# A change to a kernel

A Trainium2 kernel in raw Bass. Each change is traced through the code before it is run; then its result is given, and at the end why.

## The inputs

From the reference program:

~~~python
D_MODEL = 1024
BATCH = 1
SEQ = 512
DEPTH = 1
HEAD_DIM = 64
NSA_HEADS = 6
NSA_KV_HEADS = 2
NSA_GROUP = NSA_HEADS // NSA_KV_HEADS
CMP_BLOCK = 32
CMP_STRIDE = 16
CMP_HIDDEN = 256
SLC_BLOCK = 64
SLC_TOPN = 8
WIN = 512
NSA_QB = 64
FORCE_SCORE = 1e9
DIL_PAIRS = ((128, 1), (512, 4), (2048, 16))
DIL_HPG = 2
DIL_HEADS = DIL_HPG * len(DIL_PAIRS)
DIL_QB = 128
HG_HEADS = 4
HG_DIM = 64
HG_CHUNK = 64
LB_TINY = 1e-30
D_FF = 4 * D_MODEL
PLE_DIM = 256
EPS = 1e-6
NEG = -1e30
NSA_Q_W = NSA_HEADS * HEAD_DIM
NSA_KV_W = NSA_KV_HEADS * HEAD_DIM
DIL_W = DIL_HEADS * HEAD_DIM
HG_W = HG_HEADS * HG_DIM
IN_WIDTHS = (NSA_Q_W,) + (NSA_KV_W,) * 6 + (3 * NSA_HEADS,) + (DIL_W,) * 3 + (HG_W,) * 4
IN_TOTAL = sum(IN_WIDTHS)
MIX_W = NSA_Q_W + DIL_W + HG_W
kernel_name = 'hybrid_nsa_dilated_hgrn2_parallel'
_drawn_inputs = setup_inputs
def setup_inputs(seed: int = 0) -> dict:
    key = jax.random.key(seed)
    ks = jax.random.split(key, 18)
    f32 = jnp.float32
    def nrm(k, shape, fan_in):
        return jax.random.normal(k, shape, f32) * (fan_in ** -0.5)
    def gain(k, shape):
        return 1.0 + 0.05 * jax.random.normal(k, shape, f32)
    return {
        'x': jax.random.normal(ks[0], (BATCH, SEQ, D_MODEL), f32),
        'p': jax.random.normal(ks[1], (DEPTH, BATCH, SEQ, PLE_DIM), f32),
        'w_in': nrm(ks[2], (DEPTH, D_MODEL, IN_TOTAL), D_MODEL),
        'w_out': nrm(ks[3], (DEPTH, MIX_W, D_MODEL), MIX_W),
        'cmp_pos': 0.02 * jax.random.normal(ks[4], (DEPTH, 2, CMP_BLOCK, HEAD_DIM), f32),
        'cmp_w1': nrm(ks[5], (DEPTH, 2, CMP_BLOCK * HEAD_DIM, CMP_HIDDEN), CMP_BLOCK * HEAD_DIM),
        'cmp_w2': nrm(ks[6], (DEPTH, 2, CMP_HIDDEN, HEAD_DIM), CMP_HIDDEN),
        'hg_lb': 0.1 * jax.random.normal(ks[7], (DEPTH, HG_W), f32),
        'g_pre_mix': gain(ks[8], (DEPTH, D_MODEL)),
        'g_post_mix': gain(ks[9], (DEPTH, D_MODEL)),
        'g_pre_mlp': gain(ks[10], (DEPTH, D_MODEL)),
        'g_post_mlp': gain(ks[11], (DEPTH, D_MODEL)),
        'w_up': nrm(ks[12], (DEPTH, D_MODEL, D_FF), D_MODEL),
        'w_down': nrm(ks[13], (DEPTH, D_FF, D_MODEL), D_FF),
        'g_ple': gain(ks[14], (DEPTH, D_MODEL)),
        'w_ple_gate': nrm(ks[15], (DEPTH, D_MODEL, D_MODEL), D_MODEL),
        'w_ple_proj': nrm(ks[16], (DEPTH, PLE_DIM, D_MODEL), PLE_DIM),
    }
def setup_inputs(seed=0):
    import zlib
    import numpy as np
    out = dict(_drawn_inputs(seed))
    spreads = {}
    factors = {'cmp_pos': 6.727, 'g_ple': 23.925}
    for name, (base, spread) in spreads.items():
        noise = np.random.default_rng([zlib.crc32(name.encode()), seed]).standard_normal(out[name].shape)
        drawn = base * np.exp(spread * noise) if base else spread * noise
        out[name] = jnp.asarray(drawn.astype(out[name].dtype))
    for name, factor in factors.items():
        out[name] = (out[name] * factor).astype(out[name].dtype)
    return out
~~~

## The kernel

This version passes the check below. Parts that the changes do not touch are left out, as marked.

~~~python
import concourse.bass as bass
from concourse import mybir
from contextlib import ExitStack
import numpy as np
P = 128
SEQ, DM, DFF, PLE = 512, 1024, 4096, 256
TT = SEQ // P
KT = DM // P
HD = 64
NH, NKV, NG = 6, 2, 3
CB, CS, NC, NCP = 32, 16, 31, 32
CC = 4 * NC + 2
# ... lines 13 to 77 left out
def build(nc, xn, xt, wst, gpre, gvec, gpost, pos, w2, ctab, lmask, eye, out):
# ... lines 79 to 81 left out
    with ctx:
# ... lines 83 to 96 left out
        at = [0]
        def take(n):
            a = at[0]
            at[0] += n
            assert at[0] <= AW, at[0]
            return a
        def view(a, n):
            return arena[:, a:a + n]
        tab = view(take(TB_W), TB_W)
        aT = take(11 * SEQ)
        T = view(aT, 11 * SEQ).rearrange("p (j t) -> p j t", t=SEQ)
        Q0, KS, KW, DQ0, DK0 = 0, 3, 4, 5, 8
        V = view(take(5 * SEQ), 5 * SEQ).rearrange("p (v j e) -> p v j e", v=5, e=P)
        VS, VW, DV0 = 0, 1, 2
        HG = view(take(1024), 1024).rearrange("p (j t) -> p j t", j=2)
        gates = view(take(72), 72)
        small = view(take(272), 272)
        kcT = view(take(NCP), NCP)
        vcR = view(take(128), 128).rearrange("p (k e) -> p k e", k=NKV)
        w2s = view(take(256), 256).rearrange("p (b j e) -> p b j e", b=2, j=2)
        aX = take(9728)
        HQ = view(aX, 1024).rearrange("p (j t) -> p j t", j=2)
        HF = view(aX + 1024, 1024).rearrange("p (j t) -> p j t", j=2)
        HI = view(aX + 2048, 1024).rearrange("p (i c) -> p i c", i=TT)
        tA, tB, tC, tD = (view(aX + 3072 + 1024 * n, 1024) for n in range(4))
        AD = view(aX + 7168, 1024).rearrange("p (h n t) -> p h n t", h=2, t=HGC)
        KKT = tC.rearrange("p (i c) -> p i c", i=TT)
        ST = tC.rearrange("p (j c e) -> p j c e", j=2, c=8)
        DX = HF
        SQ, RS = tA.rearrange("p (j t) -> p j t", j=2), tC.rearrange("p (j t) -> p j t", j=2)
        PT = view(aX, 8192).rearrange("p (a k j t) -> p a k j t", a=2, k=NKV, j=TT)
        SR = view(aX + 8192, SRD * NKV * SEQ).rearrange("p (a n) -> p a n", a=SRD * NKV)
        halves = view(aX + 8192, 2 * NC)
        CSR = view(aX + 7168, 1024).rearrange("p (k t) -> p k t", k=NKV)
        PCT = HG.rearrange("p j t -> p (j t)").rearrange("p (k t) -> p k t", k=NKV)
        VN = HG.rearrange("p j t -> p (j t)").rearrange("p (t v e) -> p t v e", t=TT, v=2)
        DPT = view(aX, 4096).rearrange("p (h i n) -> p h i n", h=2, i=TT)
        XT = view(aX, 4096).rearrange("p (k t) -> p k t", t=SEQ)
        XN = view(aT, 4096).rearrange("p (i n) -> p i n", i=TT)
        all1 = view(aT + 4096, P)
        sqs = view(aX + 4096, 2048).rearrange("p (a n) -> p a n", a=2)
        diag0 = view(aX + 6144, 512).rearrange("p (t n) -> p t n", t=TT)
        aC = aT + DQ0 * SEQ
        KCV = view(aC, 1024).rearrange("p (b t) -> p b t", b=2)
        KD = view(aC + 1024, 1024).rearrange("p (b a u) -> p b a u", b=2, a=2)
        CTS = [u[:, :, :].rearrange("p a t -> p (a t)")[:, 0:16 * CC].rearrange("p (m c) -> p m c", c=CC)
               for u in (Uhi, Ulo)]
        CA = view(aC + 2048, 1024).rearrange("p (b k u) -> p b k u", b=2, k=NKV)
        def cmp_parts(b):
            for mh in range(2):
                yield (8 * mh, CA[:, b].rearrange("p k (m n) -> p m k n", m=8)[:, :, :, mh:mh + NC])
# ... lines 148 to 153 stand in the diff
        CHa = aC + 2816
        CH = view(CHa, 248).rearrange("p (b j n) -> p b j n", b=2, j=2)
        masks = view(take(7 * HGC), 7 * HGC).bitcast(i32).rearrange("p (l t) -> p l t", t=HGC)
        at[0] = max(at[0], aX + 8192 + SRD * NKV * SEQ)
        ones = view(take(P), P)
        PR = view(TB_NSA, 4096).rearrange("p (i n) -> p i n", i=TT)
        assert TB_NSA + 4096 <= TB_W
        at[0] = TB_W
        H = view(take(4096), 4096).rearrange("p (i n) -> p i n", i=TT)
        Y = view(take(4096), 4096).rearrange("p (i n) -> p i n", i=TT)
        EX = view(take(3072), 3072).rearrange("p (m j n) -> p m j n", m=3, j=2)
        aU = take(4096)
        aR = take(3 * PAN)
        U = view(aU, 4096).rearrange("p (k t) -> p k t", t=SEQ)
        TMP = view(0, 1024).rearrange("p (k t) -> p k t", k=4)
        ACC = {1: Y[:, 0:2, 0:512], 3: Y[:, 0:2, 512:1024], 2: Y[:, 2:4, 0:512], 6: Y[:, 2:4, 512:1024],
               4: EX[:, 0], 5: EX[:, 1], 7: EX[:, 2]}
        SLOT = [raw[:, 0, :], raw[:, 1, :]] + [view(aR + PAN * n, PAN) for n in range(3)]
        gain0 = view(aU, 1024)
        squares0 = view(aU + 2048, 2048).rearrange("p (a n) -> p a n", a=4)
        gain1 = view(0, 1024)
        LATE_AT = (2, 3, 4, 0)
        YG = view(aR, 4096).rearrange("p (i n) -> p i n", i=TT)
        squares = view(aR + 4096, 2048).rearrange("p (a n) -> p a n", a=4)
        Gsig = EX.rearrange("p m j n -> p (m j n)")[:, 0:2048].rearrange("p (a n) -> p a n", a=4)
        ident_s = sb("ident_s", [P, P], fp32)
        gpre_s = sb("gpre_s", [P, KT], fp32)
        gvec_s = sb("gvec_s", [P, 2, KT], fp32)
        pos_s = sb("pos_s", [P, 2, 16], fp32)
        st = sb("st", [P, 64], fp32)
        ident = ident_s[:, :]
        ss_a, bias_a, rs_y, rs_h, ss_h = (st[:, o:o + 8] for o in (0, 8, 16, 24, 48))
        eps, warm = st[:, 56:57], st[:, 57:58]
        rs_sq = st[:, 32:36]
        ntab = tab[:, TB_NSA:TB_NSA + NH * SEQ].rearrange("p (h n) -> p h n", h=NH)
        d0tab = tab[:, TB_D0:TB_D0 + 512].rearrange("p (h n) -> p h n", h=2)
        d12tab = tab[:, TB_D12:TB_D12 + 4 * D12W].rearrange("p (h g n) -> p h g n", h=2, g=2)
        ctb = tab[:, TB_CMP:TB_CMP + 768].rearrange("p (k n) -> p k n", k=NKV)
        rst = V[:, 4, :, :].rearrange("p j e -> p (j e)")
        R = tab[:, TB_RST:TB_RST + SEQ]
        mneg = small[:, 0:64]
        den = small[:, 64:128]
        rden = small[:, 128:192]
        cst = small[:, 192:216]
        csum = small[:, 216:240]
        dec = small[:, 240:256]
        blk = small[:, 256:272]
        raw_in = [sem("raw_in0"), sem("raw_in1")]
# ... lines 202 to 253 left out
        kd_done = sem("kd_done")
# ... lines 255 to 263 left out
        hg_mm = sem("hg_mm")
# ... lines 265 to 272 left out
        st_ev = sem("st_ev")
        ad_mm = sem("ad_mm")
# ... lines 275 to 334 left out
        def t_job(g, c, dst, scale=1.0):
            jobs.append((g, "T", c, P, None, dst, scale))
        def far_job(g, c, dst, scale=1.0):
            jobs.append((g, "F", c, P, None, dst, scale))
        def b_job(g, w, t, parts):
            jobs.append((g, "B", 0, w, t, parts, 1.0))
        def h_job(g, b):
            jobs.append((g, "H", 0, b, None, CHN[0:CC, b, :], 1.0))
        def q_job(g, c, j):
            t_job(g, c, T[:, Q0 + j, :], -HD ** -0.5)
        for j in range(2):
            t_job(0, j * P, HF[:, j, :])
        for j in range(2):
            t_job(1, j * P, HQ[:, j, :])
        for b in range(2):
            t_job(2, b * P, KCV[:, b, :])
        for t in range(TT):
            b_job(4, 402, t, [(0, 256, HI[:, t, :]), (256, P, V[:, VS, t, :]), (384, 18, gates[:, 18 * t:18 * t + 18])])
        for j in range(2):
            t_job(5, j * P, HG[:, j, :])
        q_job(6, 1024, 0)
        t_job(7, 1024, T[:, KS, :])
        q_job(8, 1024, 1)
        h_job(9, 0)
        q_job(9, 1024, 2)
        t_job(10, 1024, T[:, KW, :])
        jobs.append((11, "Q", 1024, P, None, T[:, DQ0, :], -HD ** -0.5))
        far_job(12, 1024, T[:, DQ0 + 1, :], -HD ** -0.5)
        h_job(13, 1)
        far_job(13, 1024, T[:, DQ0 + 2, :], -HD ** -0.5)
        BANK = (0, 1, 2, 3, 0, 1, 2, 3, 0, 1, 2, 3, 1, 2, 3, 0, 1, 2, 3, 1, 0, 2)
        for t in range(TT):
            jobs.append((14, "V", 0, 512, t, (V[:, VW:DV0 + 1, t, :], VN[:, t, :, :]), 1.0))
        for j in range(2):
            (far_job if j else t_job)(16, j * P, T[:, DK0 + j, :])
        far_job(G_PT, 0, T[:, DK0 + 2, :])
        panel_jobs = {g: [n for n, j in enumerate(jobs) if j[0] == g] for g in range(N_IN)}
        SPREAD = panel_jobs[14] + panel_jobs[16] + panel_jobs[17]
        H_JOB = [n for n, j in enumerate(jobs) if j[1] == "H"]
        H_PANELS = range(6, 14)
        NARROW = (*H_PANELS, G_PT)
        def job_bank(n):
            return PB[BANK[n]]
        def bank_free(n):
            return max([m for m in range(n) if BANK[m] == BANK[n]], default=None)
        def scaled(n):
            return jobs[n][1] in ("T", "Q", "F")
        def evac_of(n):
            count = sum(1 for m in range(n + 1) if scaled(m) == scaled(n))
            return (row_evac if scaled(n) else job_evac), count
        def last_scaled(n):
            return max(m for m in range(n) if scaled(m))
# ... lines 387 to 393 stand in the diff
            steps.append(("gemm", g))
            if g == 2:
# ... lines 396 to 403 stand in the diff
                steps.append(("state_mm",))
            if g == 10:
                steps.append(("hg_values",))
            if g == 0:
                steps.append(("decay_clip",))
                steps.append(("split", 2))
            if g == 3:
                steps.append(("cmp_im2col",))
            if g == 4:
                steps.append(("cmp_split",))
            if 0 < g < 13 and g != 2:
                steps.append(("split", g + 2))
            if g == 11:
# ... lines 417 to 424 stand in the diff
                steps.append(("state_decay",))
        steps += [("hidden_gate",), ("nsa",)]
        PAIRS = (3, 14)
        def last_use(g):
            if g in PAIRS:
                return half_done, PAIRS.index(g) + 1
            if g < G_PT:
                return job_done, jobs_by[g]
            if g < G_OUT:
                return y_mm, 7
            if g < G_MLP:
                c = g - G_OUT
                return (half_done, 3 + c // 2) if c % 2 == 0 else (y_mm, 7 + 2 * c + 2)
            if g < G_GATE:
                c = g - G_MLP
                return ((dn_mm, 4), (dn_mm, 8), (f_mm, 8 * PAIRED + 6), (f_mm, 8 * PAIRED + 8))[c]
# ... lines 441 to 447 stand in the diff
        units = [(g, b, i) for g in range(NG) for b in range(2) for i in (3, 0, 2, 1)]
        NU, N_ROWS = len(units), NKV * len(units)
        NA = NU + TT
        TRB, OB, FB = (4, 5), 6, 7
        V_STEPS = (4,) * 8
        T_FROM = 8
        P_FROM = 21
        C_SCORES, C_TURN = 3, 11
        SPLIT_AT = {0: 15, 6: 16, 9: 17, 17: G_PLE}
        OUT_FIRST = (3, 0, 1, 2)
        HALVED = (1, 3, 4, 5, 15, 16, 17, G_PLE)
        PRODUCTS = ((3, 0), (3, 1), (0, 0), (0, 1), (1, 0), (1, 1), (2, 0))
        LATE = (2, 512)
        def products_at(u):
            return [u - P_FROM] if 0 <= u - P_FROM < len(PRODUCTS) else []
        def tile_of(u):
            return units[u][2] if u < NU else u - NU
        V_JOBS, T_JOBS = panel_jobs[14], panel_jobs[16] + panel_jobs[17]
        v_steps = [(n, k) for n in V_JOBS for k in range(KT)]
        fill_of = [v_steps[sum(V_STEPS[:u]):sum(V_STEPS[:u + 1])] for u in range(NU)]
        for m, n in enumerate(T_JOBS):
            for q in range(4):
                fill_of[T_FROM + 4 * m + q] = [(n, 2 * q), (n, 2 * q + 1)]
        def spread_ended(u):
            return [n for n, k in fill_of[u] if k == KT - 1] if u < NU else []
        def pieces(u):
            if NU + 2 <= u < NA:
                return [(5, 2 * (u - NU - 2)), (5, 2 * (u - NU - 2) + 1)]
            n = u - 6
            return [(n // TT, n % TT)] if 0 <= n < 5 * TT else []
        QB = PB[4:] + PB[:4]
        DOB = (0, 1, 2)
        ENDS = [(n % TT, slice(n // TT * 512, (n // TT + 1) * 512), QB[n][:, :]) for n in range(7)]
        ENDS += [(3, slice(512 + 256 * a, 768 + 256 * a), QB[(7, 0)[a]][:, 0:256]) for a in range(2)]
        ORDER = (3, 6, 2, 1, 5, 4, 7)
        SUMS = (6, 2, 1, 5, 7)
        uses = []
        for q in range(PAIRED):
            p = q - 1
            uses += [(q, "u0")] + [(p, 5)] * (q > 0) + [(q, "u1")] + [(p, 4)] * (q > 0) + [(q, "u2")]
            uses += [(p, 7)] * (q > 0) + [(q, "u3"), (q, 3), (q, 6), (q, 2), (q, 1)]
        uses += [(PAIRED, "u0"), (PAIRED - 1, 5), (PAIRED, "u1"), (PAIRED - 1, 4), (PAIRED - 1, 7)]
        USE = {key: n for n, key in enumerate(uses)}
        IN_HALVES = [(q, name) for q, name in uses if name in (6, 2, 1) or name == "u0" and q]
        M_AT = {(q, i): 7 * q + n for q in range(PAIRED) for n, i in enumerate(ORDER)}
        SLOTS = [dict(P=0, Q=2, R=3, S=1, T=4)]
        for q in range(PAIRED):
            a = SLOTS[q]
            SLOTS.append(dict(P=a["T"], Q=a["S"], R=a["Q"], S=a["R"], T=a["P"]))
# ... lines 497 to 539 left out
        def _(sp):
# ... lines 541 to 560 left out
            for g in range(2, G_OUT + 4):
# ... lines 562 to 568 left out
                if g == 4:
                    for b in range(2):
                        sp.wait_ge(kd_done, b + 1)
# ... lines 572 to 621 left out
        def _(pool):
# ... lines 623 to 640 left out
            for b in range(2):
                nc.gpsimd.tensor_copy(KD[:, b].rearrange("p a (m n) -> p a m n", m=8),
                                      KCV[:, b].rearrange("p (n m a) -> p a m n", m=8, a=2)).then_inc(kd_done, 1)
# ... lines 644 to 647 left out
        def _(act):
# ... lines 649 to 685 left out
            for step in steps:
# ... lines 687 to 721 left out
                    else:
                        hi(step[1])
                elif step[0] == "gemm":
                    if step[1] == 0:
                        act.wait_ge(r_mm, 1)
                        nc.scalar.activation(R, PB[4][:, :], ACT.Copy).then_inc(r_done, 1)
                    for n in panel_jobs[step[1]]:
                        _, kind, _, w, tiles, dst, scale = jobs[n]
                        if scaled(n):
                            continue
                        act.wait_ge(job_done, n + 1)
                        src = job_bank(n)[:, :]
                        if kind == "B":
                            for c, cw, part in dst:
                                ins = nc.scalar.activation(part, src[:, c:c + cw], ACT.Copy, scale=rs_h[:, tiles:tiles + 1])
                            ins.then_inc(job_evac, 1)
                            continue
                        nc.scalar.activation(dst, src[0:CC, 0:256], ACT.Copy).then_inc(job_evac, 1)
                elif step[0] == "decay":
                    act.wait_ge(hx, 1)
                    nc.scalar.activation(tB, tA, ACT.Exp, scale=-1.0).then_inc(hy, 1)
                    act.wait_ge(hx, 2)
                    link(nc.scalar.activation(tA, tA, ACT.Exp))
                    nc.scalar.activation(tA, tA, ACT.Ln, bias=1.0).then_inc(hy, 1)
                    act.wait_ge(hy, 1)
                    nc.scalar.activation(tD, tB, ACT.Ln, bias=1.0).then_inc(hy, 1)
                    act.wait_ge(hx, 3)
                    hf = HF.rearrange("p j t -> p (j t)")
                    nc.scalar.activation(hf, hf, ACT.Sigmoid, scale=-1.0).then_inc(hy, 1)
                elif step[0] == "level_start":
                    act.wait_ge(arg_done, 1)
                    nc.scalar.activation(tA, tA, ACT.Exp).then_inc(dec_done, 1)
                elif step[0] == "level":
                    act.wait_ge(arg_done, step[1])
                    nc.scalar.activation(tA, tA, ACT.Exp).then_inc(dec_done, 1)
                elif step[0] == "cmp_split":
                    act.wait_ge(small_in, 48)
                    for b in range(2):
                        act.wait_ge(cmp_in[b], 4 * 16)
                        for m, src in cmp_parts(b):
                            nc.scalar.activation(cmp_columns(b, m, 0), src, ACT.Copy).then_inc(ct_hi, 1)
                        nc.scalar.activation(CTS[b][:, :, 4 * NC], pos_s[:, b, :], ACT.Copy).then_inc(ct_hi, 1)
                elif step[0] == "state_decay":
                    act.wait_ge(arg_done, STATE)
                    nc.scalar.activation(tA, tA, ACT.Exp).then_inc(dec_done, 1)
                    nc.scalar.activation(tB, tB, ACT.Exp).then_inc(dec_done, 1)
                    nc.scalar.activation(dec, blk, ACT.Exp).then_inc(dec_done, 1)
                elif step[0] == "gates":
# ... lines 770 to 775 stand in the diff
                    act.wait_ge(chT_mm, 1)
                    nc.scalar.activation(CHS, PB[OB][:, 0:248], ACT.Sigmoid).then_inc(gate_sig, 1)
                elif step[0] == "state_turn":
                    for a in range(2):
                        act.wait_ge(kt_mm, a + 1)
                        nc.scalar.activation(KKT[:, 2 * a:2 * a + 2, :], PB[6 + a][:, :].rearrange("p (i c) -> p i c", i=2),
                                             ACT.Copy).then_inc(kt_ev, 1)
                    act.wait_ge(qk_done, STATE + 1)
                    for j in range(2):
                        nc.scalar.activation(DX[:, j, :].rearrange("p (e c) -> p e c", c=8),
                                             dec[:, 8 * j:8 * j + 8].unsqueeze(1).broadcast_to([P, HD, 8]),
                                             ACT.Copy).then_inc(dx_done, 1)
                elif step[0] == "state_mm":
                    act.wait_ge(ps_mm, 1)
                    for cp in range(2):
                        nc.scalar.activation(tA.rearrange("p (n a) -> p n a", a=2)[:, :, cp], PB[4 + cp][:, :],
                                             ACT.Copy).then_inc(ps_ev, 1)
                elif step[0] == "hg_values":
                    act.wait_ge(hg_mm, 7)
                    for j in range(2):
                        act.wait_ge(st_done, j + 1)
                        nc.scalar.activation(ST[:, j], tD[:, j * SEQ:(j + 1) * SEQ].rearrange("p (e c) -> p c e", c=8),
                                             ACT.Copy).then_inc(st_ev, 1)
                    act.wait_ge(hgo_mm, 1)
                    for cp in range(2):
                        nc.scalar.activation(tA.rearrange("p (n a u) -> p n a u", a=2, u=HGC)[:, :, cp, :],
                                             PB[4 + cp][:, :].rearrange("p (n u) -> p n u", u=HGC),
                                             ACT.Square).then_inc(hgo_sq, 1)
                elif step[0] == "hg_norm":
                    for j in range(2):
                        act.wait_ge(ms_mm, j + 1)
                        link(nc.scalar.activation(RS[:, j, :], PB[6 + j][:, :], ACT.Ln, bias=eps))
                    nc.scalar.activation(tC, tC, ACT.Exp, scale=-0.5).then_inc(rs_done, 1)
                elif step[0] == "nsa":
                    def t_copy(u):
                        i, a = tile_of(u), (u // TT) % 2
                        if u % TT == 0 and u >= 2 * TT:
                            act.wait_ge(pv_done, u // TT - 1)
                        if u >= NU:
                            lo_i = P if i == 0 else 0
                            for k in range(NKV):
                                act.wait_ge(t_mm, NKV * u + k + 1)
                                nc.scalar.activation(DPT[:, k, i, lo_i:512], PB[TRB[k]][:, lo_i:512], ACT.Copy).then_inc(t_ev, 1)
                            return
                        for k in range(NKV):
                            act.wait_ge(t_mm, NKV * u + k + 1)
                            nc.scalar.activation(PT[:, a, k, 0:i + 1, i * P:(i + 1) * P],
# ... lines 823 to 844 left out
                    for u in range(NA + 2):
# ... lines 846 to 880 left out
                        if u == 3:
                            for j in range(2):
                                act.wait_ge(oh_done, 1)
                                nc.scalar.activation(Uhi[:, 3 + j, :], tD[:, j * SEQ:(j + 1) * SEQ],
# ... lines 885 to 1059 left out
        def _(dve):
# ... lines 1061 to 1105 left out
                if count > 1:
                    dve.wait_ge(wsum, 5 * q + count - 1)
                elif q:
                    dve.wait_ge(use_lo, USE[q - 1, 7] + 1)
                else:
                    dve.wait_ge(lo_done, G_OUT + 4)
                if count in (3, 4):
                    dve.wait_ge(use_lo, USE[q, 3 if count == 3 else 2] + 1)
                V2.tensor_tensor(at_slot(q, into), at_slot(q, one), at_slot(q, other), op).then_inc(wsum, 1)
            def left_sum(q, i):
                n = 5 * q + SUMS.index(i)
                dve.wait_ge(f_sq, 8 * q + (4 if i == 6 else 8))
                if n:
                    dve.wait_ge(usum, n)
                if i == 6 and q:
                    dve.wait_ge(op_lo, 2 * M_AT[q - 1, 1] + 2)
                elif i in (1, 5):
                    dve.wait_ge(op_lo, 2 * M_AT[q, 6 if i == 1 else 3] + 2)
                into, one, other, op = {6: (TMP, (1, 0), (0, 0), ALU.subtract),
                                        2: (quarter_u(1, 0), (1, 0), (1, 1), ALU.add),
                                        1: (TMP, (0, 0), (1, 1), ALU.add),
                                        5: (quarter_u(0, 0), (0, 0), (0, 1), ALU.add),
                                        7: (quarter_u(0, 1), (0, 1), (1, 1), ALU.subtract)}[i]
                V2.tensor_tensor(into, quarter_u(*one), quarter_u(*other), op).then_inc(usum, 1)
            def left_low(q, i, h):
                dve.wait_ge(op_hi, 2 * M_AT[q, i] + h + 1)
                V2.tensor_tensor(piece(Ulo, q, i, h), M_LEFT[i][:, 2 * h:2 * h + 2, :],
                                 piece(Uhi, q, i, h).bitcast(fp32), ALU.subtract).then_inc(op_lo, 1)
            def accumulate(q, i):
                m = M_AT[q, i]
                dve.wait_ge(m_mm, m + 1)
                if q:
                    dve.wait_ge(m_acc, 2 * M_AT[q - 1, i] + 2)
                else:
                    dve.wait_ge(acc_zero, 2)
                for j in range(2):
                    V2.tensor_tensor(ACC[i][:, j, :], ACC[i][:, j, :], QB[4 + 2 * (m % 2) + j][:, :],
                                     ALU.add).then_inc(m_acc, 1)
            def level_args(lev):
                dve.wait_ge(hg_k, 1)
                if lev > 1:
                    dve.wait_ge(qk_done, lev - 1)
                L = LEVELS[lev - 1]
                tb = tB.rearrange("p (n a u) -> p n a u", a=2, u=L // 2)
                ta = tA.rearrange("p (n a u) -> p n a u", a=2, u=L // 2)
                mid = tb[:, :, 0, L // 2 - 1:L // 2].broadcast_to([P, 1024 // L, L // 2])
                V2.tensor_tensor(ta[:, :, 1, :], tb[:, :, 1, :], mid, ALU.subtract).then_inc(dve_seq, 1)
                V2.tensor_tensor(ta[:, :, 0, :], mid, tb[:, :, 0, :], ALU.subtract).then_inc(arg_done, 1)
# ... lines 1154 to 1161 stand in the diff
                link(V2.tensor_tensor(e[:, :, 1, :], q[:, :, 1, :], d[:, :, 1, :], ALU.mult))
                V2.tensor_tensor(e[:, :, 0, :], f[:, :, 0, :], d[:, :, 0, :], ALU.mult).then_inc(qk_done, 1)
            def scale_rows(n, bank):
                _, kind, _, _, _, dst, scale = jobs[n]
                dve.wait_ge(job_done, n + 1)
                if kind == "T":
                    V2.scalar_tensor_tensor(out=dst, in0=bank[:, :], scalar=scale, in1=R, op0=ALU.mult,
                                            op1=ALU.mult).then_inc(row_evac, 1)
                    return
                if kind == "F":
                    V2.scalar_tensor_tensor(out=dst.rearrange("p (r u) -> p u r", r=DIL),
                                            in0=bank[:, :].rearrange("p (u r) -> p u r", r=DIL), scalar=scale,
                                            in1=R.rearrange("p (u r) -> p u r", r=DIL), op0=ALU.mult,
                                            op1=ALU.mult).then_inc(row_evac, 1)
                    return
                for i in range(TT):
                    c = slice(i * P, (i + 1) * P)
                    ins = V2.scalar_tensor_tensor(out=dst[:, c].rearrange("p (r u) -> p u r", u=32),
                                                  in0=bank[:, c].rearrange("p (u r) -> p u r", r=DIL), scalar=scale,
                                                  in1=R[:, c].rearrange("p (u r) -> p u r", r=DIL), op0=ALU.mult,
                                                  op1=ALU.mult)
                ins.then_inc(row_evac, 1)
            for step in steps:
                if step[0] == "gemm":
                    if step[1] == 0:
                        dve.wait_ge(r_done, 1)
                    if step[1] == 11:
                        dve.wait_ge(hg_gated, 1)
                    for n in panel_jobs[step[1]]:
                        if scaled(n) and step[1] != 1:
                            scale_rows(n, job_bank(n))
                elif step[0] == "norm0":
                    dve.wait_ge(eye_in, 16)
                    link(V2.memset(halves[96:P, :], 1.0))
                    V2.tensor_tensor(halves[0:4 * NC, :], ident_s[0:4 * NC, 0:2 * NC], ident_s[0:4 * NC, 2 * NC:4 * NC],
                                     ALU.add).then_inc(halves_set, 1)
                    for t in range(TT):
                        dve.wait_ge(x_rms, t + 1)
                        link(V2.reciprocal(rs_h[:, t:t + 1], rs_h[:, t:t + 1]))
                        V2.tensor_scalar(diag0[:, t, :], ident, rs_h[:, t:t + 1], None, ALU.mult).then_inc(x_diag, 1)
                elif step[0] == "scale0":
                    dve.wait_ge(gain_in, 16)
                    for k in range(KT):
                        if k in (0, 2):
                            c = slice(k * 256, k * 256 + 512)
                            dve.wait_ge(w_hi, k // 2 + 1)
                            V2.tensor_tensor(Wlo[:, 0, c], raw[:, 0, c], Whi[:, 0, c].bitcast(fp32),
# ... lines 1209 to 1227 left out
                elif step[0] == "decay":
# ... lines 1229 to 1231 left out
                    V2.tensor_scalar(tC, hf, X_SPLIT, None, ALU.is_lt).then_inc(hx, 1)
# ... lines 1233 to 1236 left out
                    link(V2.scalar_tensor_tensor(out=tA, in0=tA, scalar=LOG_TINY - X_SPLIT, in1=tC,
                                                 op0=ALU.add, op1=ALU.mult))
                    dve.wait_ge(hy, 3)
                    link(V2.tensor_tensor(tA, tA, tD, ALU.subtract))
# ... lines 1241 to 1252 left out
                elif step[0] == "level":
# ... lines 1254 to 1266 left out
                elif step[0] == "state_mm":
                    dve.wait_ge(ps_ev, 2)
                    dve.wait_ge(dx_done, 2)
                    for j in range(2):
                        s = slice(j * SEQ, (j + 1) * SEQ)
                        V2.tensor_tensor_scan(tD[:, s], DX[:, j, :], tA[:, s], 0.0, ALU.mult, ALU.add).then_inc(st_done, 1)
# ... lines 1273 to 1280 left out
                elif step[0] == "level_mm":
                    lev = step[1]
                    dve.wait_ge(hg_mm, lev + 1)
                    for h in range(2):
                        dve.wait_ge(*((z_done, 3) if lev == 0 else (hg_ev, 2 * (lev - 1) + h + 1)))
                        into, of = AD[:, h], level_banks(lev)[h][:, :].rearrange("p (n t) -> p n t", t=HGC)
                        where = masks[:, lev, :].unsqueeze(1).broadcast_to([P, 8, HGC])
                        if lev == 6:
# ... lines 1289 to 1310 left out
                elif step[0] == "nsa":
# ... lines 1312 to 1314 left out
                    def hg_out():
                        dve.wait_ge(rs_done, 1)
                        dve.wait_ge(hgo_ev, 2)
                        V2.tensor_tensor(tD, tB, tC, ALU.mult).then_inc(oh_done, 1)
                    def hg_lo():
                        for j in range(2):
                            dve.wait_ge(mix_hi, j + 1)
                            V2.tensor_tensor(Ulo[:, 3 + j, :], tD[:, j * SEQ:(j + 1) * SEQ], Uhi[:, 3 + j, :].bitcast(fp32),
# ... lines 1323 to 1653 left out
        def _(pe):
# ... lines 1655 to 1699 left out
            for step in steps:
# ... lines 1701 to 1768 left out
                elif step[0] == "level_mm":
                    lev = step[1]
                    if lev == 0:
                        pe.wait_ge(hg_k, 1)
                        pe.wait_ge(*evac_of(jobs_by[1] - 1))
                        Qs, Ks = HQ, HF
                    else:
                        pe.wait_ge(qk_done, lev)
                        Qs = Ks = level_pairs(lev).rearrange("p (j t) -> p j t", j=2)
                    if lev >= 2:
                        pe.wait_ge(hg_ev, 2 * (lev - 1))
                    for j in range(2):
                        for i in range(TT):
                            for h, cp in QUAD:
                                r, t = slice(h * HD, (h + 1) * HD), slice(i * P + cp * HGC, i * P + (cp + 1) * HGC)
                                last = mm(level_banks(lev)[h][cp * HGC:(cp + 1) * HGC, (j * TT + i) * HGC:(j * TT + i + 1) * HGC],
                                          Ks[r, j, t], Qs[r, j, t], start=True, stop=True)
                    last.then_inc(hg_mm, 1)
                elif step[0] == "state_turn":
                    pe.wait_ge(qk_done, STATE)
                    pe.wait_ge(hg_mm, 6)
                    pe.wait_ge(hg_ev, 2 * 6)
                    for i in range(TT):
                        for j in range(2):
                            o = (i % 2) * 256 + j * P
                            last = nc.tensor.transpose(PB[6 + i // 2][:, o:o + P], HF[:, j, i * P:(i + 1) * P], ident)
                        if i % 2:
                            last.then_inc(kt_mm, 1)
                elif step[0] == "state_mm":
                    pe.wait_ge(kt_ev, 2)
                    pe.wait_ge(hg_ev, 2 * 7)
                    pe.wait_ge(*evac_of(jobs_by[4] - 1))
                    for j in range(2):
                        for i in range(TT):
                            for cp, h in QUAD:
                                s = slice(cp * HGC, (cp + 1) * HGC)
                                bank = PB[4 + cp][h * HD:(h + 1) * HD, :].rearrange("p (j e n) -> p j e n", j=2, n=TT)
                                last = mm(bank[:, j, :, i], KKT[s, i, j * P + h * HD:j * P + (h + 1) * HD],
                                          HI[s, i, j * P + h * HD:j * P + (h + 1) * HD], start=True, stop=True)
                    last.then_inc(ps_mm, 1)
                elif step[0] == "hg_values":
                    pe.wait_ge(ps_ev, 2)
                    for j in range(2):
                        for i in range(TT):
                            for cp, h in QUAD:
                                s, c = slice(cp * HGC, (cp + 1) * HGC), slice(j * P + h * HD, j * P + (h + 1) * HD)
                                n = j * TT + i
                                last = mm(PB[4 + cp][h * HD:(h + 1) * HD, n * HGC:(n + 1) * HGC], HI[s, i, c], AD[s, h, n, :],
# ... lines 1817 to 1826 stand in the diff
                    last.then_inc(hgo_mm, 1)
                elif step[0] == "hg_norm":
                    pe.wait_ge(hgo_sq, 2)
                    pe.wait_ge(z_done, 6)
                    for j in range(2):
                        mm(PB[6 + j][:, :], ones, SQ[:, j, :], start=True, stop=True).then_inc(ms_mm, 1)
                elif step[0] == "nsa":
                    def scores(u):
                        g, b, i = units[u]
                        if u < 2:
                            pe.wait_ge(*evac_of(last_plain(SPREAD[0] - 1 + u)))
                            pe.wait_ge(*evac_of(last_scaled(SPREAD[0] - 1 + u)))
                        if u >= 2:
                            pe.wait_ge(s_ev, NKV * (u - 1))
                        if u == C_SCORES + 1:
                            pe.wait_ge(cs_add, 2)
                        for k in range(NKV):
                            r = slice(k * HD, (k + 1) * HD)
                            mm(PB[2 * (u % 2) + k][:, 0:(i + 1) * P], T[r, Q0 + g, i * P:(i + 1) * P],
                               T[r, (KS, KW)[b], 0:(i + 1) * P], start=True, stop=True).then_inc(s_mm, 1)
                    def heads_of(u):
                        return [(hh, slice(hh * HD, (hh + 1) * HD), PB[2 * (u % 2) + hh]) for hh in range(2)]
                    def near_scores(u):
                        i = u - NU
                        q, a = slice(i * P, (i + 1) * P), P if i == 0 else 0
                        pe.wait_ge(s_ev, NKV * (u - 1))
                        if i == 0:
                            pe.wait_ge(*evac_of(last_plain(len(jobs))))
                            pe.wait_ge(*evac_of(last_scaled(len(jobs))))
                        for hh, p, bank in heads_of(u):
                            mm(bank[:, a:256], T[p, DQ0, q],
                               T[p, DK0, i * P + a - P:(i + 1) * P], start=True, stop=True)
                    def far_scores(u):
                        i = u - NU
                        for g in range(1, 3):
                            for r in range(DIL):
                                for hh, p, bank in heads_of(u):
                                    last = mm(bank[32 * r:32 * r + 32, 128 + g * P:256 + g * P],
                                              T[p, DQ0 + g, r * P + 32 * i:r * P + 32 * i + 32],
                                              T[p, DK0 + g, r * P:(r + 1) * P],
                                              start=True, stop=True)
                                    if g == 2 and r == DIL - 1:
                                        last.then_inc(s_mm, 1)
                    def product(n):
                        t, c = PRODUCTS[n][0], PRODUCTS[n][1] * 512
                        pe.wait_ge(lo_done, G_PLE + 1)
                        pe.wait_ge(*((y_ev, n) if n else evac_of(len(jobs) - 1)))
                        for k in range(2):
# ... lines 1875 to 2252 left out
def kernel(**inputs):
# ... lines 2254 to 2259 left out
    tiles = lambda v: v.reshape(-1, P).T
# ... lines 2261 to 2276 left out
    for name in arrays:
        arrays[name] = _np.ascontiguousarray(arrays[name])
        args.append(nc.dram_tensor(name, arrays[name].shape, _mybir.dt.from_np(arrays[name].dtype),
                                   kind="ExternalInput").ap())
    args.append(nc.dram_tensor("out", (SEQ, DM), _mybir.dt.float32, kind="ExternalOutput").ap())
# ... lines 2282 to 2284 left out
~~~

## The check

Each version is built for the chip and then run in the instruction-level simulator with its race detector on. The run must end, and the outputs must be finite and agree with the reference within bounds. A version can fail by a data race, a semaphore race, a deadlock, NaN or inf, wrong values, a read of memory that it has not written, or a refusal by the build. The simulator fills memory that was never written with NaN and refuses most reads of bytes that still belong to an earlier tile.

## Change 1, to the kernel above

~~~diff
--- before.py
+++ after.py
@@ -148,6 +148,7 @@
         def cmp_columns(b, m, s):
             return CTS[b][:, m:m + 8, 2 * NC * s:2 * NC * (s + 1)].rearrange("p m (k n) -> p m k n", k=NKV)
         GS = view(aC, 1024)
+        LP = view(aC, 1024)
         CHN = view(aC + 1536, 512).rearrange("p (b j) -> p b j", b=2)
         CHS = view(aC + 2048, 248)
         PC = view(aC + 2048, 768)
@@ -387,7 +388,7 @@
         def last_plain(n):
             return max(m for m in range(n) if not scaled(m))
         jobs_by = [sum(1 for j in jobs if j[0] <= g) for g in range(N_IN)]
-        LEVEL_AT = {g: g - 2 for g in range(2, 9)}
+        VISITS = {2: (0,), 4: (1, 2), 5: (3, 4), 7: (5, 6)}
         STATE = 7
         steps = [("scale0",), ("split", 1), ("norm0",)]
         for g in range(14):
@@ -396,8 +397,10 @@
                 steps.append(("level_start",))
             if g == 2:
                 steps.append(("split", g + 2))
-            if g in LEVEL_AT:
-                steps.append(("level_mm", LEVEL_AT[g]))
+            for lev in VISITS.get(g, ()):
+                steps.append(("level_mm", lev))
+            if g == 4:
+                steps.append(("level", 4))
             if g == 8:
                 steps.append(("state_turn",))
             if g == 9:
@@ -417,8 +420,8 @@
                 steps.append(("hg_norm",))
             if g == 0:
                 steps.append(("decay",))
-            if g in LEVEL_AT and LEVEL_AT[g] + 2 <= 6:
-                steps.append(("level", LEVEL_AT[g] + 2))
+            if g in (2, 3, 5, 6):
+                steps.append(("level", g))
             if g == 5:
                 steps.append(("gates",))
             if g == 7:
@@ -441,7 +444,7 @@
             c = g - G_GATE
             return (half_done, 5 + c // 2) if c % 2 == 0 else (gt_mm, 2 * c + 2)
         def level_pairs(lev):
-            return tC if lev % 2 else tD
+            return {1: tC, 2: tD, 3: LP, 4: tC, 5: tD, 6: tC}[lev]
         def level_banks(lev):
             return (PB[4], PB[5]) if lev % 2 == 0 else (PB[6], PB[7])
         QUAD = ((0, 0), (1, 1), (0, 1), (1, 0))
@@ -770,6 +773,7 @@
                     act.wait_ge(*evac_of(last_plain(jobs_by[5])))
                     act.wait_ge(*evac_of(last_scaled(jobs_by[5])))
                     act.wait_ge(ct_lo, 6)
+                    act.wait_ge(hg_mm, 4)
                     nc.scalar.activation(gates, gates, ACT.Sigmoid).then_inc(gate_sig, 1)
                     nc.scalar.activation(GS, HG.rearrange("p j t -> p (j t)"), ACT.Sigmoid).then_inc(gate_sig, 1)
                 elif step[0] == "hidden_gate":
@@ -1154,8 +1158,10 @@
                 seq[0] += 1
             def level_products(lev):
                 dve.wait_ge(dec_done, lev)
-                if lev > 2:
-                    dve.wait_ge(hg_mm, lev - 1)
+                if lev == 3:
+                    dve.wait_ge(kd_done, 2)
+                if lev > 3:
+                    dve.wait_ge(hg_mm, {4: 2, 5: 3, 6: 5}[lev])
                 L = LEVELS[lev - 1]
                 e, d, q, f = (v.rearrange("p (n a u) -> p n a u", a=2, u=L // 2) for v in (
                     level_pairs(lev), tA, HQ.rearrange("p j t -> p (j t)"), HF.rearrange("p j t -> p (j t)")))
@@ -1817,10 +1823,12 @@
                                           start=(n == 0), stop=False, skip_group_check=True)
                     last.then_inc(ad_mm, 1)
                     pe.wait_ge(st_ev, 2)
-                    pe.wait_ge(ad_mm, 1)
-                    for j in range(2):
-                        for c in range(1, 8):
-                            for h in range(2):
+                    for cross in range(2):
+                        if cross:
+                            pe.wait_ge(ad_mm, 1)
+                        for j in range(2):
+                            for c in range(1, 8):
+                                h = (c + cross) % 2
                                 d, n = slice(h * HD, (h + 1) * HD), j * TT + c // 2
                                 last = mm(PB[4 + c % 2][d, n * HGC:(n + 1) * HGC], ST[d, j, c - 1, :],
                                           HQ[d, j, c * HGC:(c + 1) * HGC], start=False, stop=True, skip_group_check=True)
~~~

### Trace

1. The diff, hunk by hunk.
   - `LP = view(aC, 1024)` is a new name over `aC..aC+1024`, shared with `KCV` and `GS`.
   - `VISITS` replaces `LEVEL_AT`: `level_mm` 0 after panel 2, levels 1 and 2 after 4, 3 and 4 after 5, 5 and 6 after 7.
   - `("level", 4)` moves ahead of `cmp_split` in panel 4. Levels 2, 3, 5 and 6 keep their panels.
   - `level_pairs` becomes 1 tC, 2 tD, 3 LP, 4 tC, 5 tD, 6 tC.
   - ACT `gates` gains `act.wait_ge(hg_mm, 4)`.
   - `level_products` gets new waits on `kd_done` and `hg_mm`.
   - PE `hg_values` reorders the state products into two `cross` passes, with `ad_mm` waited before the second.

2. Where are the products issued? The DVE `level` body is left out. `level_args(lev)` waits `qk_done >= lev - 1` and `level_products(lev)` waits `dec_done >= lev`, so each level runs args, exp, products. The old slots fit products of a level either in its own step or in the next one. The diff's `{4: 2, 5: 3, 6: 5}` and the need for a third buffer at level 3 fit the first reading: products 3 run in panel 3 while tC and tD still await their matmuls in panel 4. Under the second reading, DVE would wait in `level_mm` 4 for products it issues later. The printed lines do not decide this, so it remains a risk.

3. Do the visits hang under the first reading?
   - Panel 2: ACT and DVE prepare level 1 at `level_start`, PE runs level 0, then products 2 follow. Products 1 are not printed, but precede args 2 by `qk_done >= 1`.
   - Panel 3: products 3 wait `kd_done >= 2`. The pool copies read `KCV`, whose evacuations are in DVE's earlier panel-2 gemm. SP already waits both counts at g == 4, so they do not need the new level.
   - Panel 4: PE level 1 waits `qk_done >= 1`, level 2 waits 2 and `hg_ev >= 2` from level 0. DVE evacuates both, then products 4 wait `hg_mm >= 2`, which level 1 supplies.
   - Panel 5: PE level 3 needs `qk_done` 3 and `hg_ev` 4; level 4 needs 4 and 6. All come from panel 4 or earlier. Products 5 then wait `hg_mm >= 3`, already reached.
   - Panel 6: products 6 wait `hg_mm >= 5`, the end of level 4 in panel 5.
   - Panel 7: levels 5 and 6 need `qk_done` 5 and 6, `hg_ev` 8 and 10. `state_decay` comes afterwards.

   No printed wait points forward.

4. Is each pair buffer free when rewritten? `hg_mm` is n+1 after level n.
   - tC at level 4 replaces level 1, released by `hg_mm` 2.
   - tD at level 5 replaces level 2, released by 3.
   - tC at level 6 replaces level 4, released by 5.

   The counts name the correct readers. DVE's halves write all 1024 columns, `e[:, :, 1, :]` and `e[:, :, 0, :]`, before `qk_done` advances.

5. LP and its aliases. `KCV` is `(b t)` over exactly 1024 columns; `KD`, `CA` and `CHN` begin at 1024, 2048 and 1536, so LP does not overlap them. The old KCV bytes are read by Pool; both `kd_done` increments precede LP. The next writer is ACT's `GS`, which can overwrite LP while level 3 still reads it unless ordered. `hg_mm >= 4` means level 3 ended, and PE reaches that level in panel 5 before needing `gate_sig`. `T[:, DQ0]` and `DQ0 + 1` come in panels 11 and 12. The space does not grow.

6. tC now holds level 6, whereas before it held level 5. `KKT = tC`, and ACT writes it after `kt_mm`. PE's `state_turn` still waits only `hg_mm >= 6`, one short of level 6. Can ACT overwrite tC early? The level 6 matmuls precede the transposes on PE; the Trainium skill's TensorE page says matmuls start and complete in program order, and a transpose is a matmul with transpose mode on. Thus `kt_mm` follows those reads. There is also a semaphore route, if the hidden state work follows its step: DVE `level_mm` 6 waits `hg_mm >= 7` in panel 7, before `state_decay` there supplies the values ACT waits for with `arg_done, STATE`. ACT reaches `state_turn` afterwards. The stale-looking 6 does no harm. `ST` later waits `hg_mm >= 7`, still the total count.

7. PSUM of paired visits. Even levels use banks 4 and 5, odd levels 6 and 7, so two neighbouring levels in one visit use different banks. `hg_ev >= 2 * (lev - 1)` covers the last level in the same banks. PE `state_turn` waits 12, covering level 5 in banks 6 and 7; `state_mm` waits 14, covering level 6 in banks 4 and 5. The new order preserves those counts.

8. The split in `hg_values`. An AD matmul has row tile `cp`, bank `4 + cp`, output half `h`. A state product has row tile `h`, bank `4 + c % 2`, output half `h`.
   - With `cross` 0, `h = c % 2`: c = 1 uses row tile 1 and bank 5, c = 2 row tile 0 and bank 4, c = 7 row tile 1 and bank 5. This is the same row tile as every AD matmul into that bank.
   - With `cross` 1, h flips. Row tile 1 now writes bank 4 half 1, and row tile 0 bank 5 half 0. The AD writers there used the other row tile, so the `ad_mm` wait is needed and stands before this pass.

   The PSUM page warns that different row tiles must not meet in one bank; its measured error is per bank and quadrant. Can cross 0 still be in flight when cross 1 starts? They may share a bank, row tile 0 in half 0 and row tile 1 in half 1, but never a quadrant. The measured collision condition does not apply, although the vendor's broader bank wording remains a concern. The earlier inner loop over h also put both row tiles side by side in one bank.

9. Coverage and accumulation. Each of c 1..7 gets both h values across the passes, so all 28 products remain. Every one uses `start=False` onto columns the AD matmuls already wrote, with `start=(n == 0)` clearing each bank half once beforehand. In cross 0 the same row tile's add follows in PE order; in cross 1 the wait supplies it. `st_ev >= 2` precedes all reads of `ST`. `last` is the final matmul (j 1, c 7, h 0), and in-order completion makes `hgo_mm` cover both banks.

10. `level` 4 before `cmp_split`: both ACT and DVE take the same step list, and `ct_hi` work moves later in panel 4 only. `gates` still asks for `ct_lo >= 6` in panel 5, after `cmp_split`. The new operands are ordinary fp32 SBUF views, legal for DVE and PE.

11. No fault follows from the printed lines. The riskiest new access is the reuse of `aC` as LP, closed on one side by `dve.wait_ge(kd_done, 2)` and on the other by `act.wait_ge(hg_mm, 4)`. If it fails, a hang through the hidden `level` body or a race in the less fenced state products is likeliest. The forecast is a pass.

Verdict before the run: it passes the check (chance of passing: 82 in 100).

### Result

The version passed the check. It also gave the right result on a Trainium2 chip.

## Why change 1 passed

A near version failed with a data race:

~~~text
PsumBankConflict: PSUM bank conflict (core 0): PE WRITE(bank5) and the earlier PE WRITE(bank5) both use PSUM bank 5, partitions 0-31, and nothing orders them: the earlier instruction is PE instruction #765 and engine PE is only synchronized with PE instructions through #701. PSUM collision: two Tensor Engine matmuls from different row tiles (stationary operands at SBUF partitions 64 and 0, tiling mode 64x64) write the same PSUM bank quadrant (partitions 0-63 and 0-63) without ordering. The PE array runs different row tiles of one tiling mode concurrently; on trn2 this is NRT error 1004 (PSUM_COLLISION) at 4 or more fp32 columns per matmul and silently wrong sums at 1-2 columns.
[cut]
~~~

From that version to this one (the hunks that bear on the fault; 7 others are left out):

~~~diff
--- before.py
+++ after.py
@@ -1818,7 +1824,10 @@
                     last.then_inc(ad_mm, 1)
                     pe.wait_ge(st_ev, 2)
-                    for j in range(2):
-                        for c in range(1, 8):
-                            for h in range(2):
+                    for cross in range(2):
+                        if cross:
+                            pe.wait_ge(ad_mm, 1)
+                        for j in range(2):
+                            for c in range(1, 8):
+                                h = (c + cross) % 2
                                 d, n = slice(h * HD, (h + 1) * HD), j * TT + c // 2
                                 last = mm(PB[4 + c % 2][d, n * HGC:(n + 1) * HGC], ST[d, j, c - 1, :],
~~~

The place that the message reports is bank 5, half 0, which `hg_values` writes; bank 4, half 1 is exposed in the same way. An AD matmul writes `PB[4 + cp]` with row tile `cp`; a state product writes `PB[4 + c % 2]` with row tile `h`. With h = 0 and odd c, the product uses rows at 0, while the AD matmul for that quadrant (cp = 1, h = 0) uses rows at 64.

The near version goes from `pe.wait_ge(st_ev, 2)` straight into the old loops, with no `ad_mm` wait. `st_ev` tells nothing about the AD matmuls. The last AD product of `QUAD` is cp 1, h 0 and the first state product is j 0, c 1, h 0: likely the pair reported on bank 5, stationary operands at 64 and 0.

The deciding rule, from the message and the PSUM page: different row tiles of one tiling mode writing one bank quadrant must be ordered. Here `h = (c + cross) % 2` keeps pass 0 on the AD matmuls' row tile in each bank (h = c % 2). `if cross: pe.wait_ge(ad_mm, 1)` then stands before every product that flips it. Passes 0 and 1 share a bank only in different halves.

In the kernel before the change, the unconditional `pe.wait_ge(ad_mm, 1)` protected the same loops.

The trace in hindsight. The forecast was right. Step 8 decided it: it paired row tile, bank and half for both passes and found the `ad_mm` wait necessary, exactly the line the near run shows missing. The 28 products and the last one (j 1, c 7, h 0) recount correctly. Step 11 called LP the riskiest new access; it also named a race in the state products as a likely failure, and that is the one the near run shows. Steps 2 and 3 leaned on the left-out DVE `level` body, and the semaphore route of step 6 on the left-out state work; the run settles that neither a hang nor a race follows. The vendor's broader wording about whole banks stays open as a general rule: the chip run gave the right result, but does not prove that the two passes overlapped.

To carry over. When matmuls are reordered around a wait on their own engine, list row tile, tiling mode, bank and output quadrant of both groups, and check that every pair with the same tiling mode, bank and quadrant but different row tiles still has a wait or an explicit drain between.
